# A change to a kernel

A Trainium2 kernel in raw Bass. Each change is traced through the code before it is run; then its result is given, and at the end why.

## The inputs

From the reference program:

~~~python
D_MODEL = 1024
BATCH = 1
SEQ = 1024
DEPTH = 1
GRID_W = 64
CTX_LEN = 256
HEAD_DIM = 64
ATTN_WIDTH = D_MODEL // 2
N_Q_HEADS = ATTN_WIDTH // HEAD_DIM
N_KV_HEADS = N_Q_HEADS // 4
Q_PER_KV = N_Q_HEADS // N_KV_HEADS
KV_WIDTH = N_KV_HEADS * HEAD_DIM
WINDOW = 128
BLOCK = 128
ROPE_BASE = 10000.0
RWKV_WIDTH = D_MODEL // 2
RWKV_HEAD_DIM = 64
RWKV_HEADS = RWKV_WIDTH // RWKV_HEAD_DIM
DECAY_LORA = 32
ICLR_LORA = 32
GATE_LORA = 96
RWKV_IN_WIDTH = 3 * RWKV_WIDTH + DECAY_LORA + ICLR_LORA + GATE_LORA
SHORT_CONV = 3
N_BRANCHES = 2
IN_WIDTH = ATTN_WIDTH + 2 * KV_WIDTH + RWKV_IN_WIDTH + N_BRANCHES * D_MODEL
D_FF = 4 * D_MODEL
N_MOD = 6
NORM_EPS = 1e-6
LNX_EPS = 1e-5 * RWKV_HEAD_DIM
IN_SPLITS = [ATTN_WIDTH, ATTN_WIDTH + KV_WIDTH, ATTN_WIDTH + 2 * KV_WIDTH,
             ATTN_WIDTH + 2 * KV_WIDTH + RWKV_IN_WIDTH]
DEPTH_2 = 2
SGU_HEADS = 4
SGU_HEAD_DIM = 64
SGU_W = SGU_HEADS * SGU_HEAD_DIM
CHUNK = 128
FNET_GROUPS = 4
FNET_GROUP_DIM = 64
V_DIM = 128
def setup_inputs(seed=0):
    out = dict(first_inputs(seed))
    for name, value in second_inputs(seed + 1).items():
        if name != "x":
            out[name + "_2"] = value
    return out
def setup_inputs(seed=0):
    import zlib
    import numpy as np
    out = dict(_drawn_inputs(seed))
    spreads = {}
    factors = {'ctx': 4.329,
     'norm1_g': 3.337,
     'sink': 64.0,
     'decay_w0': 3.139,
     'decay_w2': 3.361,
     'k_k': 8.0,
     'k_a': 2.74,
     'lnx_w': 8.0,
     'lnx_b': 8.0,
     'ctx_2': 7.539,
     'c_ctx_2': 3.0,
     'b_ada_2': 4.355,
     'sgu_norm_2': 8.0,
     'b_sgu_2': 8.0,
     'q_lora_norm_2': 8.0,
     'kv_lora_norm_2': 8.0,
     'q_norm_2': 8.0,
     'k_norm_2': 8.0}
    for name, (base, spread) in spreads.items():
        noise = np.random.default_rng([zlib.crc32(name.encode()), seed]).standard_normal(out[name].shape)
        drawn = base * np.exp(spread * noise) if base else spread * noise
        out[name] = jnp.asarray(drawn.astype(out[name].dtype))
    for name, factor in factors.items():
        out[name] = (out[name] * factor).astype(out[name].dtype)
    return out
~~~

## The kernel

This version passes the check below. Parts that the changes do not touch are left out, as marked.

~~~python
from contextlib import ExitStack
import numpy as np
import concourse.bass as bass
from concourse import mybir
F32 = mybir.dt.float32
I32 = mybir.dt.int32
U32 = mybir.dt.uint32
F32R = mybir.dt.float32r
ALU = mybir.AluOpType
ACT = mybir.ActivationFunctionType
AX = mybir.AxisListType
P = 128
D = 1024
KT = D // P
L = 1024
C = 256
T = L + C
CHUNKS = [(0, 512), (512, 512), (1024, 256)]
LAT = CHUNKS[:2]
HD = 64
NQ = 8
WQ, WKV, WRW = 512, 128, 1696
# ... lines 23 to 30 left out
    def sb(self, name, shape, dt=F32):
        return self.stack.enter_context(self.nc.sbuf_tensor(f"{self.name}_{name}", shape, dt))
    def ps(self, name, shape, dt=F32):
        return self.stack.enter_context(self.nc.psum_tensor(f"{self.name}_{name}", shape, dt))
    def sem(self, name):
        self.sems.append(self.nc.alloc_semaphore(name=f"{self.name}_{name}"))
        return self.sems[-1]
    def slots(self, name, n=2):
        return [self.sem(f"{name}{b}") for b in range(n)]
# ... lines 40 to 45 left out
    def __init__(self, eng, sem, i=None, per=0):
        self.eng, self.sem, self.i, self.per, self.n = eng, sem, i, per, 0
# ... lines 48 to 51 left out
    def close(self):
        assert self.i is None or self.n == self.per, f"{self.n} links, not {self.per}"
# ... lines 54 to 74 left out
    def multiply(self, pe, b, ordinal, rhs, kt, spans, ps, rows=P):
# ... lines 76 to 87 left out
            def _(act):
                for k in range(x.shape[1]):
                    nc.scalar.activation(hi[:, k], x[:, k], ACT.Copy).then_inc(hi_done, 1)
            @block.vector
            def _(dve):
                for k in range(x.shape[1]):
                    dve.wait_ge(hi_done, k + 1)
                    nc.vector.tensor_tensor(lo[:, k], x[:, k], hi[:, k].bitcast(F32), ALU.subtract)
# ... lines 96 to 98 left out
    STEPS = 6 * D // W
    def __init__(self, nc, s, ident, conds, w_ada, b_ada, mod, banks, pt):
        self.nc, self.ident, self.conds, self.w_ada, self.b_ada = nc, ident, conds, w_ada, b_ada
        self.mod, self.banks, self.pt, self.slots = mod, banks, pt, len(banks)
        self.cond_sb, self.silu_sb = s.sb("cond", [P, KT, 2]), s.sb("silu_sb", [P, KT, 2])
        self.bias = s.sb("bias", [P, 6 * KT, 2])
# ... lines 105 to 153 left out
        ps, pt = s.ps("ps", [P, 3, 512]), s.ps("pt", [P, 512])
# ... lines 155 to 157 left out
            def _(sp):
                m.load_small(sp)
                m.load(sp)
            @block.scalar
            def _(act):
                m.silu(act)
                with act.Fori(0, m.STEPS // m.slots) as i:
                    for b in range(m.slots):
                        m.read_out(act, b, i)
            @block.tensor
            def _(pe):
                pe.wait_ge(m.silu_done, 1)
                with pe.Fori(0, m.STEPS // m.slots) as i:
                    for b in range(m.slots):
                        m.multiply(pe, b, i)
                m.turn(pe)
            @block.vector
            def _(dve):
                m.add_bias(dve)
def load_transposed(nc, name, ident, src, dst, tokens, beside=()):
    TURNS = tokens // P // 2
    with Stage(nc, name) as s:
        rows = s.sb("rows", [P, 2, D])
        ps = s.ps("ps", [P, 2, KT, P])
# ... lines 182 to 185 left out
            def _(sp):
                with sp.Fori(0, TURNS) as i:
                    for b in range(2):
                        sp.wait_ge(turned[b], i)
                        sp.dma_start(rows[:, b], src[bass.ds((i * 2 + b) * P, P), :]).then_inc(full[b], 16)
            @block.gpsimd
            def _(pool):
                for to, dram in beside:
                    pool.dma_start(to, dram).then_inc(others_loaded, 16)
                if beside:
                    pool.wait_ge(others_loaded, 16 * len(beside))
# ... lines 197 to 206 left out
            def _(act):
                with act.Fori(0, TURNS) as i:
                    act.wait_ge(turned[0], i + 1)
                    nc.scalar.activation(dst[:, :, bass.ds(i * 2 * P, P)], ps[:, 0], ACT.Copy).then_inc(free[0], 1)
            @block.vector
            def _(dve):
                with dve.Fori(0, TURNS) as i:
                    dve.wait_ge(turned[1], i + 1)
                    nc.vector.tensor_copy(dst[:, :, bass.ds(i * 2 * P + P, P)], ps[:, 1]).then_inc(free[1], 1)
# ... lines 216 to 226 left out
        ps = s.ps("ps", [P, len(spans), 512])
        g_loaded, squared, summed, mean_done = s.sem("g"), s.sem("squared"), s.sem("summed"), s.sem("mean")
        rooted, gain_done = s.sem("rooted"), s.sem("gain")
        inv_done, scaled_done, out_done, chain_sem = s.sem("inv"), s.sem("scaled"), s.sem("out"), s.sem("chain")
        with nc.Block() as block:
            @block.sync
            def _(sp):
                if g_vec is not None:
                    with nc.allow_non_contiguous_dma("a vector into columns"):
                        sp.dma_start(g[:], g_vec.rearrange("(k p) -> p k", p=P)).then_inc(g_loaded, 16)
# ... lines 237 to 262 left out
            def _(pe):
                for m, (n, c0, w) in enumerate(spans):
                    for k in range(KT):
                        pe.wait_ge(squared, m * KT + k + 1)
                        nc.tensor.matmul(ps[:, m, 0:w], ones, sq[:, (m * KT + k) % 2, 0:w], start=(k == 0),
                                         stop=(k == KT - 1)).then_inc(summed, 1)
# ... lines 269 to 311 left out
            def _(sp):
                sp.dma_start(by_tiles(dram), src).then_inc(stored, 16)
                sp.wait_ge(stored, 16)
def load_matrix(nc, name, dram, dst):
    with Stage(nc, name) as s:
        loaded = s.sem("loaded")
        with nc.Block() as block:
            @block.sync
            def _(sp):
                sp.dma_start(dst[:], dram).then_inc(loaded, 16)
                sp.wait_ge(loaded, 16)
# ... lines 323 to 329 left out
        ps = s.ps("ps", [P, 3, 512])
        pr = s.ps("pr", [P, 2, 512])
        pv = s.ps("pv", [P, 2, 512])
        loaded, mul_done = s.sem("loaded"), s.slots("mul")
        w = SplitWeights(nc, s, KT, mul_done, 1)
        raw_done, rot_done, rot_read = s.sem("raw"), s.sem("rot"), s.sem("rot_read")
        cos_done, v_done, v_read, chain_sem = s.sem("cos"), s.sem("v"), s.sem("v_read"), s.sem("chain")
# ... lines 337 to 353 left out
            def _(pool):
                for m in range(NT):
                    w.split(pool, m % 2, m // 2, full=32 * (m // 2 + 1) if m < 4 else 80)
# ... lines 357 to 410 left out
        ps = s.ps("ps", [P, 2, 2, 512])
# ... lines 412 to 415 left out
            def _(sp):
                with sp.Fori(0, NT // 2) as i:
                    for b in range(2):
                        w.load(sp, b, i, by_tiles(w_gl)[:, :, bass.ds(i * (2 * P) + b * P, P)])
            @block.gpsimd
            def _(pool):
                with pool.Fori(0, NT // 2) as i:
                    for b in range(2):
                        w.split(pool, b, i)
            @block.tensor
            def _(pe):
                with pe.Fori(0, NT // 2) as i:
                    for b in range(2):
                        pe.wait_ge(ps_free[b], i)
                        w.multiply(pe, b, i, h, KT, LAT, ps[:, b])
# ... lines 431 to 442 left out
def project_rwkv(nc, name, h, w_rw, conv_w, rkv, lora_a, lora_b):
    NT = 14
    with Stage(nc, name) as s:
        cw = s.sb("cw", [P, 3, NT])
        raw = s.sb("raw", [P, 2, T + 4])
        ps = s.ps("ps", [P, 2, 3, 512])
# ... lines 449 to 451 left out
        chain_sem = s.sem("chain")
        SEQS = [(1, 0, L), (L + 3, L, C)]
        with nc.Block() as block:
# ... lines 455 to 469 left out
            def _(pool):
                with pool.Fori(0, 7) as i:
                    for b in range(2):
                        w.split(pool, b, i)
# ... lines 474 to 482 left out
            def copy_out(act, b, rows):
                for (r0, t0, n) in ((1, 0, 512), (513, 512, 512), (L + 3, L, C)):
                    ev = nc.scalar.activation(raw[0:rows, b, r0:r0 + n], ps[0:rows, b, t0 // 512, 0:n], ACT.Copy)
                ev.then_inc(ps_free[b], 1)
            @block.scalar
            def _(act):
                act.wait_ge(zeroed, 1)
                with act.Fori(0, 6) as i:
                    for b in range(2):
                        act.wait_ge(ps_full[b], i + 1)
                        act.wait_ge(conv_done[b], i)
                        copy_out(act, b, P)
                for b, rows in ((0, P), (1, 32)):
                    act.wait_ge(ps_full[b], 7)
                    act.wait_ge(conv_done[b], 6)
                    copy_out(act, b, rows)
            def convolve(dve, chain, b, rows, dst, weight, done):
                for r0, t0, n in SEQS:
                    out = dst(t0, n)
                    chain(nc.vector.tensor_scalar(out, raw[0:rows, b, r0 - 1:r0 - 1 + n], weight(0), None, ALU.mult))
                    chain(nc.vector.scalar_tensor_tensor(out, raw[0:rows, b, r0:r0 + n], weight(1), out,
                                                         ALU.mult, ALU.add))
                    ins = nc.vector.scalar_tensor_tensor(out, raw[0:rows, b, r0 + 1:r0 + 1 + n], weight(2), out,
                                                         ALU.mult, ALU.add)
                ins.then_inc(done, 1)
            @block.vector
            def _(dve):
                nc.vector.memset(raw[:], 0.0).then_inc(zeroed, 1)
                dve.wait_ge(cw_loaded, 96)
                with dve.Fori(0, 6) as i:
                    chain = Chain(dve, chain_sem, i, 8)
                    for b in range(2):
                        dve.wait_ge(ps_free[b], i + 1)
                        m = i * 2 + b
                        convolve(dve, chain, b, P, lambda t0, n: rkv[:, bass.ds(m, 1), t0:t0 + n].rearrange(
                            "p a t -> p (a t)"), lambda j: cw[:, j, bass.ds(m, 1)], conv_done[b])
                    chain.close()
                chain = Chain(dve, chain_sem)
                chain.n = 48
                for b, rows, dst in ((0, P, lora_a), (1, 32, lora_b)):
# ... lines 523 to 677 stand in the diff
        kvec, g2 = s.sb("kvec", [P, 4]), s.sb("g2", [96, 512])
        kk, ones64, kk_stored = s.sb("kk", [P, 4, T]), s.sb("ones64", [P, P]), s.sem("kk_stored")
        sq, rs = s.sb("sq", [P, 2, 512]), s.sb("rs", [P, 2, 512])
        hg, gout = s.sb("hg", [96, L]), s.sb("gout", [P, 2, L])
        ps, pg = s.ps("ps", [P, 2, 512]), s.ps("pg", [P, 2, 2, 512])
        loaded, scaled, squared, summed, clamped = (s.sem("loaded"), s.sem("scaled"), s.sem("squared"),
                                                    s.sem("summed"), s.sem("clamped"))
        rooted, keys_done, lora_done, chain_sem = s.sem("rooted"), s.sem("keys"), s.sem("lora"), s.sem("chain")
        g_ready, g_done, g_copied = s.sem("g_ready"), s.sem("g_done"), s.sem("g_copied")
        g_stored = s.slots("g_stored")
        with nc.Block() as block:
            @block.sync
            def _(sp):
# ... lines 691 to 693 left out
                sp.dma_start(ones64[:], cst["ones64"]).then_inc(loaded, 16)
# ... lines 695 to 737 left out
            def _(dve):
                chain = Chain(dve, chain_sem)
# ... lines 740 to 742 left out
                def scale(q):
# ... lines 744 to 767 left out
    def at(self, i, *name, ahead=0):
        return i * len(self.names) + (ahead * len(self.names) + self.names.index(name) + 1)
# ... lines 770 to 772 left out
RCH = 64
HALF_E = 0.5 * float(np.exp(-0.5))
def recurrence(nc, name, eye, masks, reset, lora_w, ka, rkv, kk, lora_in, S, y, turns, first_token, w):
# ... lines 776 to 790 left out
    with Stage(nc, name) as s:
# ... lines 792 to 812 left out
        with nc.Block() as block:
# ... lines 814 to 976 left out
            def _(dve):
# ... lines 978 to 992 left out
                def queries(i, ahead, d):
# ... lines 994 to 996 left out
                    for q, src in enumerate((kk[:, :, t], rkv[:, 0:4, t])):
                        last = nc.vector.tensor_tensor(b["kr"][:, :, :, q], src.rearrange("p m (h i) -> p m h i", i=RCH),
# ... lines 999 to 1104 left out
        S = s.sb("S", [P, 2, 4, RCH])
# ... lines 1106 to 1119 left out
                def _(pool):
                    nc.gpsimd.memset(lora_w[:], 0.0).then_inc(started, 1)
# ... lines 1122 to 1165 left out
        pm, pv, pb, pa = s.ps("pm", [P, 512]), s.ps("pv", [P, 512]), s.ps("pb", [P, 512]), s.ps("pa", [P, 2, 512])
        loaded, zeroed, g_loaded, vec_done = s.sem("loaded"), s.sem("zeroed"), s.slots("g_loaded"), s.sem("vec")
# ... lines 1168 to 1171 left out
        chain_sem = s.sem("chain")
        yr, ones64, yr_stored = s.sb("yr", [P, 2, 512]), s.sb("ones64", [P, P]), s.slots("yr_stored")
        px, py = s.ps("px", [P, 2, 512]), s.ps("py", [P, 512])
        side = beside(s, [px[:, b] for b in range(2)], py)
# ... lines 1176 to 1179 left out
            def _(pool):
                nc.gpsimd.memset(lora_w[:], 0.0).then_inc(zeroed, 1)
                side.load_small(pool)
                side.load(pool)
# ... lines 1184 to 1281 left out
        ps = s.ps("ps", [P, 2, len(spans), 512])
# ... lines 1283 to 1286 left out
            def _(sp):
                with sp.Fori(0, tiles // 2) as i:
                    for b in range(2):
                        w.load(sp, b, i, source(i * 2 + b))
            @block.gpsimd
            def _(pool):
                with pool.Fori(0, tiles // 2) as i:
                    for b in range(2):
                        w.split(pool, b, i)
            @block.tensor
            def _(pe):
                with pe.Fori(0, tiles // 2) as i:
                    for b in range(2):
                        pe.wait_ge(ps_free[b], i)
                        w.multiply(pe, b, i, rhs, kt, spans, ps[:, b])
            @block.vector
            def _(dve):
                with dve.Fori(0, tiles // 2) as i:
                    for b in range(2):
                        dve.wait_ge(ps_full[b], i + 1)
                        read_out(i * 2 + b, ps[:, b]).then_inc(ps_free[b], 1)
# ... lines 1308 to 1324 left out
        ps = s.ps("ps", [P, 2, 2, 2, 512])
# ... lines 1326 to 1363 left out
            def _(pool):
                with pool.Fori(0, KT // 2) as i:
                    for b in range(2):
                        own = flat(out[:, bass.ds(i * 2 + b, 1)])
                        pool.wait_ge(read[b], i * 2 + 2)
                        nc.gpsimd.tensor_tensor(own, own, part[:, b], ALU.add).then_inc(added[b], 1)
# ... lines 1370 to 1376 left out
        ps = s.ps("ps", [P, 2, 2, 512])
# ... lines 1378 to 1399 left out
            def _(pool):
                tiles(pool, lambda b, q, i: w.split(pool, b, up_no(q, i)),
                      lambda b, q, i: w.split(pool, b, down_no(q, i)))
# ... lines 1403 to 1454 left out
        ps, pv = s.ps("ps", [P, 2, 3, 512]), s.ps("pv", [P, 2, 512])
        w_full, v_loaded, mul_done, read = s.slots("w_full"), s.sem("v_loaded"), s.sem("mul"), s.sem("read")
        v_done, v_read, sums, eps_done, rooted, inv_done = (s.sem("v_done"), s.sem("v_read"), s.sem("sums"),
                                                            s.sem("eps"), s.sem("rooted"), s.sem("inv"))
# ... lines 1459 to 1523 left out
        norm, bias = s.sb("norm", [P, 2]), s.sb("bias", [P, 2, P])
        z = s.sb("z", [P, 2, 2, P])
        pT, pz = s.ps("pT", [P, 4, P]), s.ps("pz", [P, 2, 512])
        loaded, turned, copied, mixed, z_done, done = (s.sem("loaded"), s.sem("turned"), s.sem("copied"),
                                                       s.sem("mixed"), s.sem("z"), s.sem("done"))
# ... lines 1529 to 1553 left out
            def _(act):
                act.wait_ge(turned, 1)
                nc.scalar.activation(wT[:], pT[:], ACT.Copy).then_inc(copied, 1)
# ... lines 1557 to 1575 left out
        pz, py = s.ps("pz", [P, 2, 512]), s.ps("py", [P, 4, 512])
        loaded, d_full = s.sem("loaded"), s.slots("d_full")
# ... lines 1578 to 1612 left out
            def _(act):
                for t in range(rows):
                    act.wait_ge(z_done, t + 1)
                    nc.scalar.activation(Z[:, t].rearrange("p m j c -> p (m j c)"), pz[:, t % 2], ACT.Copy
                                         ).then_inc(z_read, 1)
# ... lines 1618 to 1628 left out
def latent_norm(nc, name, ones, x, tiles, width, vec, spans):
    units = [(t0, n) for t0, n in spans]
    with Stage(nc, name) as s:
        g = s.sb("g", [P, tiles])
        sq, rs = s.sb("sq", [P, tiles, 512]), s.sb("rs", [P, 512])
        ps = s.ps("ps", [P, 512])
        loaded, squared, summed, eps_done, rooted, done, chain_sem = (
            s.sem("loaded"), s.sem("squared"), s.sem("summed"), s.sem("eps"), s.sem("rooted"), s.sem("done"),
            s.sem("chain"))
        with nc.Block() as block:
            @block.sync
            def _(sp):
                with nc.allow_non_contiguous_dma("a vector into columns"):
                    sp.dma_start(g[:], vec.rearrange("(k p) -> p k", p=P)).then_inc(loaded, 16)
# ... lines 1643 to 1660 left out
            def _(dve):
                chain = Chain(dve, chain_sem)
                dve.wait_ge(loaded, 16)
                for q, (t0, n) in enumerate(units):
# ... lines 1665 to 1671 left out
                    for k in range(tiles):
                        own = x[:, k, t0:t0 + n]
                        last = nc.vector.scalar_tensor_tensor(own, own, g[:, k:k + 1], rs[:, 0:n], ALU.mult, ALU.mult)
                    last.then_inc(done, 1)
def heads_qk(nc, name, cst, ones, latent, kt, w_nope, w_rope, shared, norm, spans, nope, rope, spare):
    units = [(t0, n, m) for t0, n in spans for m in range(MH // 2)]
    NU = len(units)
    W = 512
# ... lines 1680 to 1684 left out
        raw, side = s.sb("raw", [P, 2, W]), s.sb("side", [P, 2, W])
# ... lines 1686 to 1688 left out
        loaded, table_full = s.sem("loaded"), s.slots("table_full")
# ... lines 1690 to 1692 left out
        inv_done, side_done, rope_out = s.sem("inv"), s.sem("side"), s.sem("rope_out")
        chain_sem = s.sem("chain")
# ... lines 1695 to 1828 left out
        ps = s.ps("ps", [P, 2, 512])
        loaded, done, read = s.sem("loaded"), s.sem("done"), s.sem("read")
        with nc.Block() as block:
            @block.sync
            def _(sp):
                sp.dma_start(w[:], w_ukv.rearrange("p (h c) -> p h c", h=MH)[:, :, NOPE:]).then_inc(loaded, 16)
# ... lines 1835 to 1843 left out
            def _(act):
                for t in range(T // P):
                    act.wait_ge(done, t + 1)
                    nc.scalar.activation(v[:, t], ps[:, t % 2], ACT.Copy).then_inc(read, 1)
def attend(nc, name, ident, q_nope, q_rope, k_nope, k_rope, v, q0, blocks, k0, mixT):
    NK = T - k0
# ... lines 1850 to 1852 left out
    TURNS, U = blocks // 2, 2 * MH
    SC = QK ** -0.5
    with Stage(nc, name) as s:
        qn, qr = s.sb("qn", [P, 2, MH, P]), s.sb("qr", [P, 2, 2, P])
        prob, probT = s.sb("prob", [P, 2, NK]), s.sb("probT", [P, nt, P])
        nmax, total, inv = s.sb("nmax", [P, 2]), s.sb("total", [P, 2]), s.sb("inv", [P, 2])
        out = s.sb("out", [P, 2, MH * VD])
        pS, pT = s.ps("pS", [P, 3 * 512]), s.ps("pT", [P, 12, P])
        pO, pY = s.ps("pO", [P, 512]), s.ps("pY", [P, MH, P])
        staged, turned_out = s.slots("staged"), s.slots("turned_out")
# ... lines 1863 to 1865 left out
        s_full, max_done, sums, t_done = s.sem("s_full"), s.sem("max"), s.sem("sums"), s.sem("t_done")
        copied_a, copied_v, pv_done, o_done, y_copied = (s.sem("copied_a"), s.sem("copied_v"), s.sem("pv"),
                                                         s.sem("o"), s.sem("y_copied"))
        chain_sem = s.sem("chain")
        with nc.Block() as block:
# ... lines 1871 to 1879 left out
            def _(pe):
                with pe.Fori(0, TURNS) as i:
                    def scores(u):
# ... lines 1883 to 1895 left out
                    def turn(u):
# ... lines 1897 to 1899 left out
                        for j in range(nt):
                            tr = nc.tensor.transpose(pT[:, j], prob[:, u % 2, j * P:(j + 1) * P], ident)
                        tr.then_inc(t_done, 1)
                    def weigh(u):
# ... lines 1904 to 1911 left out
                    def turn_out(b):
                        pe.wait_ge(o_done, i * U + (b + 1) * MH)
                        pe.wait_ge(y_copied, i * 2 + b)
                        for h in range(MH):
                            tr = nc.tensor.transpose(pY[:, h], out[:, b, h * VD:(h + 1) * VD], ident)
# ... lines 1917 to 1927 left out
            def _(act):
                with act.Fori(0, TURNS) as i:
                    for u in range(U):
                        p = u % 2
                        act.wait_ge(max_done, i * U + u + 1)
                        nc.scalar.activation(prob[:, p], pS[:, 0:NK], ACT.Exp, bias=nmax[:, p:p + 1], scale=SC,
                                             accum_out=total[:, p:p + 1]).then_inc(sums, 1)
                        act.wait_ge(t_done, i * U + u + 1)
                        act.wait_ge(pv_done, i * U + u)
                        if nt > SPLIT:
                            nc.scalar.activation(probT[:, SPLIT:nt], pT[:, SPLIT:nt], ACT.Copy).then_inc(copied_a, 1)
                        else:
                            nc.scalar.activation(nmax[:, p:p + 1], nmax[:, p:p + 1], ACT.Copy).then_inc(copied_a, 1)
            @block.vector
            def _(dve):
                with dve.Fori(0, TURNS) as i:
                    chain = Chain(dve, chain_sem, i, (3 if LEAD else 2) * U)
                    def outputs(u):
                        b, h, p = u // MH, u % MH, u % 2
                        dve.wait_ge(pv_done, i * U + u + 1)
                        nc.vector.tensor_scalar(out[:, b, h * VD:(h + 1) * VD], pO[:, 0:VD], inv[:, p:p + 1], None,
                                                ALU.mult).then_inc(o_done, 1)
                    def copy_out(b):
                        dve.wait_ge(turned_out[b], i + 1)
                        nc.vector.tensor_copy(mixT[:, 4:8, bass.ds((i * 2 + b) * P + q0, P)], pY[:]
                                              ).then_inc(y_copied, 1)
                    for u in range(U):
# ... lines 1955 to 1958 left out
                        dve.wait_ge(s_full, i * U + u + 1)
                        chain(nc.vector.tensor_reduce(nmax[:, p:p + 1], pS[:, LEAD:NK], AX.X, ALU.max, negate=True))
                        if LEAD:
                            nc.vector.tensor_scalar(nmax[:, p:p + 1], nmax[:, p:p + 1], lead[:, p:p + 1], SC, ALU.min,
                                                    ALU.mult).then_inc(max_done, 1)
                        else:
                            nc.vector.tensor_scalar(nmax[:, p:p + 1], nmax[:, p:p + 1], SC, None, ALU.mult
                                                    ).then_inc(max_done, 1)
                        if u:
                            outputs(u - 1)
                        if u == MH + 1:
                            copy_out(0)
                        dve.wait_ge(sums, i * U + u + 1)
                        chain(nc.vector.reciprocal(inv[:, p:p + 1], total[:, p:p + 1]))
                        dve.wait_ge(t_done, i * U + u + 1)
                        nc.vector.tensor_copy(probT[:, 0:SPLIT], pT[:, 0:SPLIT]).then_inc(copied_v, 1)
                    outputs(U - 1)
                    copy_out(1)
                    chain.close()
def col(mod, n, j=0):
    return mod[:, n * KT:(n + 1) * KT, j]
def first_mixers(nc, cst, ident, ones, a, scratch, mod, next_mod):
    w_in = a["w_in"][0]
    c_rw = WQ + 2 * WKV
    def sb(stack, name, shape, dt=F32):
        return stack.enter_context(nc.sbuf_tensor(name, shape, dt))
    modulation(nc, "b1_mod", ident, (a["c"][0], a["c_ctx"]), a["w_ada"][0], a["b_ada"][0], mod)
    with ExitStack() as recur:
        lora_in = sb(recur, "lora_in", [65, T])
        y = sb(recur, "y", [P, 4, L])
        rkv = sb(recur, "rkv", [P, 12, T])
        with ExitStack() as with_h:
            lora_a, lora_b = flat(y[:])[:, 0:T], flat(y[:])[0:32, T:2 * T]
            h = sb(with_h, "h_hi", [P, KT, T], F32R), sb(with_h, "h_lo", [P, KT, T], F32R)
            x0 = flat(rkv[:])[:, 0:KT * L].rearrange("p (k t) -> p k t", k=KT)
            c0 = flat(rkv[:])[:, KT * L:KT * T].rearrange("p (k t) -> p k t", k=KT)
            load_transposed(nc, "load_x", ident, a["x"][0], x0, L)
            load_transposed(nc, "load_ctx", ident, a["ctx"][0], c0, C)
            norm_modulate(nc, "norm1", ones, [(x0, 0, L, h, col(mod, 0), col(mod, 1)),
# ... lines 1998 to 2006 stand in the diff
                           lora_in, scratch["g"])
        with ExitStack() as with_k:
            kk = sb(with_k, "kk", [P, 4, T])
            run_recurrences(nc, "rec", cst, ident, rkv, kk, scratch["kk"], lora_in, a["decay_w0"][0], a["decay_w2"][0],
                            a["iclr_a0"][0], a["iclr_a2"][0], a["k_a"][0], y)
        recurrence_outputs(nc, "rec_out", cst, rkv, lora_in, a["iclr_a0"][0], a["iclr_a2"][0], a["k_a"][0],
                           a["r_k"][0], a["lnx_w"][0], a["lnx_b"][0], scratch["g"], y, scratch["yr"],
                           lambda *args: Modulation(nc, args[0], ident, (a["c_2"][0], a["c_ctx_2"]), a["w_ada_2"][0],
                                                    a["b_ada_2"][0], next_mod, *args[1:]))
def first_rest(nc, ident, ones, a, scratch, mod, xT):
    def sb(stack, name, shape, dt=F32):
        return stack.enter_context(nc.sbuf_tensor(name, shape, dt))
# ... lines 2019 to 2034 left out
E_N, FE = 16, 512
FT = FE // P
def store_rows(nc, name, ident, src, tokens, dram):
    rows = tokens // P
    with Stage(nc, name) as s:
        out = s.sb("out", [P, 2, D])
        ps = s.ps("ps", [P, 2, KT, P])
        turned, copied, stored = s.sem("turned"), s.sem("copied"), s.slots("stored")
        with nc.Block() as block:
            @block.tensor
            def _(pe):
                for t in range(rows):
                    if t >= 2:
                        pe.wait_ge(copied, t - 1)
                    for k in range(KT):
                        tr = nc.tensor.transpose(ps[:, t % 2, k], src[:, k, t * P:(t + 1) * P], ident)
                    tr.then_inc(turned, 1)
# ... lines 2052 to 2066 left out
def choose_tokens(nc, name, ident, hT, w_router, groups, idx, gain, h_dram, acc_dram, beside=None):
    rows = sum(g[1] for g in groups) // P
    N = rows * P
    CAP = max(g[2] for g in groups)
    with Stage(nc, name) as s:
        w = s.sb("w", [P, KT, E_N])
        aff = s.sb("aff", [P, rows, E_N])
        top, total = s.sb("top", [P, rows]), s.sb("total", [P, rows])
# ... lines 2075 to 2079 left out
        pT = s.ps("pT", [P, 3 * 512])
        ps = s.ps("ps", [P, 2, KT, P])
# ... lines 2082 to 2084 left out
        side = None if beside is None else beside(s, [pT[:, b * 512:(b + 1) * 512] for b in range(3)], banks[:, 3])
# ... lines 2086 to 2092 left out
        turned, copied, chosen, turned_back, chain_sem = (s.sem("turned"), s.sem("copied"), s.sem("chosen"),
                                                          s.sem("turned_back"), s.sem("chain"))
        with nc.Block() as block:
# ... lines 2096 to 2108 left out
            def _(pool):
                nc.gpsimd.memset(zero[:], 0.0).then_inc(zero_set, 1)
                if side is not None:
                    side.load_small(pool)
                    side.load(pool)
            @block.tensor
            def _(pe):
# ... lines 2116 to 2122 left out
                for t in range(rows):
                    tr = nc.tensor.transpose(pT[0:E_N, t * P:(t + 1) * P], aff[:, t], ident)
                tr.then_inc(turned, 1)
                for t in range(rows):
                    if t >= 2:
                        pe.wait_ge(row_copied, t - 1)
                    for k in range(KT):
                        tr = nc.tensor.transpose(ps[:, t % 2, k], hT[:, k, t * P:(t + 1) * P], ident)
# ... lines 2131 to 2192 left out
def run_experts(nc, name, ident, groups, idx, gain, h_dram, acc_dram, w_gate, w_up, w_down):
    caps = [g[2] for g in groups]
    offs = [sum(caps[:n]) for n in range(len(caps))]
    S = sum(caps)
# ... lines 2197 to 2199 left out
    U = len(UNITS)
# ... lines 2201 to 2207 left out
        pX, pY = s.ps("pX", [P, 2, 512]), s.ps("pY", [P, 2, 512])
# ... lines 2209 to 2341 left out
    TURNS = tokens // P // 2
# ... lines 2343 to 2345 left out
        ps = s.ps("ps", [P, 2, KT, P])
# ... lines 2347 to 2349 left out
            def _(sp):
                with sp.Fori(0, TURNS) as i:
                    for b in range(2):
                        sp.wait_ge(turned[b], i)
                        sp.dma_start(rows[:, b], src[bass.ds((i * 2 + b) * P, P), :]).then_inc(full[b], 16)
# ... lines 2355 to 2380 left out
    nm = f"l{layer}_"
    tokens = L if last else T
    spans = [x for x in CHUNKS if x[0] < tokens]
    def sb(stack, name, shape, dt=F32):
        return stack.enter_context(nc.sbuf_tensor(nm + name, shape, dt))
# ... lines 2386 to 2417 left out
        parts = [(xT, col(mod, 2), 0, L)] + ([] if last else [(cT, col(mod, 2, 1), L, C)])
# ... lines 2419 to 2442 left out
        def sb(name, shape):
            return stack.enter_context(nc.sbuf_tensor(name, shape, F32))
        ident, ones = sb("ident", [P, P]), sb("ones", [P, P])
# ... lines 2446 to 2472 left out
    inv = (10000.0 ** (-np.arange(16) / 16.0)).astype(f)
# ... lines 2474 to 2480 left out
    window = np.zeros((P, L // P, 2, P), f)
# ... lines 2482 to 2495 left out
    for nm, n in (("l", L), ("c", C)):
# ... lines 2497 to 2514 left out
    arrays, a, cst = {}, {}, {}
    for group, names in ((a, _INS), (cst, None)):
        values = constants() if names is None else {name: inputs[name] for name in names}
# ... lines 2518 to 2526 left out
~~~

## The check

Each version is built for the chip and then run in the instruction-level simulator with its race detector on. The run must end, and the outputs must be finite and agree with the reference within bounds. A version can fail by a data race, a semaphore race, a deadlock, NaN or inf, wrong values, a read of memory that it has not written, or a refusal by the build. The simulator fills memory that was never written with NaN and refuses most reads of bytes that still belong to an earlier tile.

## Change 1, to the kernel above

~~~diff
--- before.py
+++ after.py
@@ -523,155 +523,194 @@
                     dve.wait_ge(ps_free[b], 7)
                     convolve(dve, chain, b, rows, lambda t0, n: dst[0:rows, t0:t0 + n],
                              lambda j: cw[0:rows, j, 12 + b:13 + b], tail_conv)
-def window_attention(nc, name, cst, ident, qT, kT, v, kpad, vpad, sink, yT):
+def window_attention(nc, name, cst, ident, qT, kT, v, sink, yT):
     H = NQ
     SC = HD ** -0.5
-    NK = C + 3 * P
-    U = 2 * H
-    TURNS = L // P // 2
-    with Stage(nc, name) as s:
-        qs, ks, vs = s.sb("qs", [P, 2, 4, P]), s.sb("ks", [P, 2, NK]), s.sb("vs", [P, 2, 3, WKV])
-        window = s.sb("window", [P, L // P, 2, P])
+    NB = L // P
+    CT = C // P
+    STEPS = [(n, m) for n in range(NB) for m in range(4)]
+    heads = (0, 1)
+    def local(n):
+        return [t for t in (n - 1, n, n + 1) if 0 <= t < NB]
+    def keys(n, j):
+        ctx = [NB + t for t in range(CT)]
+        return ctx + local(n) if j == 0 else local(n) + ctx
+    def three_before(u):
+        return sum(len(local(n)) == 3 for n, _ in STEPS[:u])
+    def base(n, j):
+        return 0 if j == 0 else 1536 - P * len(keys(n, j))
+    with Stage(nc, name) as s:
+        window = s.sb("window", [P, 2, P])
         sk, nsk = s.sb("sk", [P, H]), s.sb("nsk", [P, H])
-        prob, probT = s.sb("prob", [P, 2, NK]), s.sb("probT", [P, 2, 5, P])
-        nmax, total, rest, inv = s.sb("nmax", [P, 2]), s.sb("total", [P, 2]), s.sb("rest", [P, 2]), s.sb("inv", [P, 2])
-        nm = s.sb("nm", [P, 2])
-        pS, pT = s.ps("pS", [P, 2, 1024]), s.ps("pT", [P, 8, P])
-        pO = s.ps("pO", [P, 512])
-        loaded, padded, ready = s.sem("loaded"), s.sem("padded"), s.sem("ready")
-        staged = s.slots("staged")
-        s_full, max_done = s.slots("s_full"), s.slots("max")
-        t_done, t_copied, pv_done, sums = s.slots("t_done"), s.slots("t_copied"), s.slots("pv"), s.slots("sums")
-        sums_read = s.slots("sums_read")
-        o_done, block_done, normed, chain_sem = s.slots("o"), s.slots("block_done"), s.slots("normed"), s.sem("chain")
-        def at(i, u):
-            return i * (U // 2) + u // 2
+        prob, probT = s.sb("prob", [P, 2, 2, 5 * P]), s.sb("probT", [P, 2, 10, P])
+        nmax, nm, shift, inv = (s.sb(x, [P, 2, 2]) for x in ("nmax", "nm", "shift", "inv"))
+        rest, total = (s.sb(x, [P, 4, 2]) for x in ("rest", "total"))
+        out = s.sb("out", [P, 2, H * HD])
+        pS, pO = s.ps("pS", [P, 2, 3 * 512]), s.ps("pO", [P, 2, 512])
+        pY = pO[:, :, P:3 * P].rearrange("p b (t i) -> p b t i", i=P)
+        loaded, ready, s_full, max_done, sums = (s.sem("loaded"), s.sem("ready"), s.sem("s_full"), s.sem("max"),
+                                                 s.slots("sums"))
+        t_done, rested, copied_a, copied_v, pv_done = (s.slots("t_done"), s.sem("rested"), s.sem("copied_a"),
+                                                       s.sem("copied_v"), s.sem("pv"))
+        side_done = s.sem("side")
+        o_done, turned_out, y_copied, chain_sem = s.sem("o"), s.sem("turned_out"), s.sem("y_copied"), s.sem("chain")
         with nc.Block() as block:
             @block.sync
             def _(sp):
-                sp.dma_start(window[:], cst["window"]).then_inc(loaded, 16)
+                sp.dma_start(window[:], cst["window"][:, 1]).then_inc(loaded, 16)
                 sp.dma_start(sk[:], sink.partition_broadcast(P)).then_inc(loaded, 16)
-            @block.gpsimd
-            def _(pool):
-                for x in (kpad[:, 0:P], kpad[:, P + L:], vpad[:, 0], vpad[:, L // P + 1]):
-                    nc.gpsimd.memset(x, 0.0).then_inc(padded, 1)
-                nc.gpsimd.tensor_copy(kpad[:, P:P + L], kT[:, 0:L]).then_inc(padded, 1)
-                nc.gpsimd.tensor_copy(vpad[:, 1:1 + L // P], v[:, 0:L // P]).then_inc(padded, 1)
-                for b in range(2):
-                    nc.gpsimd.tensor_copy(ks[:, b, 0:C], kT[:, L:T]).then_inc(padded, 1)
-                pool.wait_ge(padded, 8)
-                with pool.Fori(0, TURNS) as i:
-                    for b in range(2):
-                        n = i * 2 + b
-                        pool.wait_ge(block_done[b], i)
-                        nc.gpsimd.tensor_copy(qs[:, b], qT[:, :, bass.ds(n * P, P)]).then_inc(staged[b], 1)
-                        nc.gpsimd.tensor_copy(ks[:, b, C:NK], kpad[:, bass.ds(n * P, 3 * P)]).then_inc(staged[b], 1)
-                        nc.gpsimd.tensor_copy(vs[:, b], vpad[:, bass.ds(n, 3)]).then_inc(staged[b], 1)
             @block.tensor
             def _(pe):
-                with pe.Fori(0, TURNS) as i:
-                    def scores(u):
-                        b, h, p = u // H, u % H, u % 2
-                        if h == 0:
-                            pe.wait_ge(staged[b], i * 3 + 3)
-                        pe.wait_ge(sums[p], at(i, u))
-                        r = slice(h // 4 * 64, h // 4 * 64 + 64)
-                        nc.tensor.matmul(pS[:, p, 0:512], qs[r, b, h % 4], ks[r, b, 0:512], start=True, stop=True)
-                        nc.tensor.matmul(pS[:, p, 512:NK], qs[r, b, h % 4], ks[r, b, 512:NK], start=True, stop=True
-                                         ).then_inc(s_full[p], 1)
-                    def turn(u):
-                        p = u % 2
-                        pe.wait_ge(normed[p], at(i, u) + 1)
-                        if u:
-                            pe.wait_ge(t_copied[1 - p], at(i, u - 1) + 1)
-                        else:
-                            pe.wait_ge(t_copied[1], i * (U // 2))
-                        for j in range(5):
-                            tr = nc.tensor.transpose(pT[:, j], prob[:, p, j * P:(j + 1) * P], ident)
-                        tr.then_inc(t_done[p], 1)
-                    def values(u):
-                        b, h, p = u // H, u % H, u % 2
-                        pe.wait_ge(t_copied[p], at(i, u) + 1)
-                        if u:
-                            pe.wait_ge(o_done[1 - p], at(i, u - 1) + 1)
-                        else:
-                            pe.wait_ge(o_done[1], i * (U // 2))
-                        g = h // 4 * 64
-                        for j in range(5):
-                            val = v[:, L // P + j, g:g + 64] if j < 2 else vs[:, b, j - 2, g:g + 64]
-                            mm = nc.tensor.matmul(pO[0:HD, 0:P], val, probT[:, p, j], start=(j == 0), stop=(j == 4))
-                        mm.then_inc(pv_done[p], 1)
-                    scores(0)
-                    for u in range(U):
-                        if u + 1 < U:
-                            scores(u + 1)
-                        turn(u)
-                        if u:
-                            values(u - 1)
-                    values(U - 1)
+                def scores(u):
+                    n, m = STEPS[u]
+                    loc = local(n)
+                    if u >= 2:
+                        pe.wait_ge(copied_a, u - 1)
+                        pe.wait_ge(copied_v, u - 1)
+                    three = len(loc) == 3
+                    c0, l0 = L, loc[0] * P
+                    parts = [(0, 256, l0, 256), (1, 1024, l0 + (P if three else 0), 256), (0, 0, c0, C), (1, 1280, c0, C)]
+                    if three:
+                        parts = [(0, 512, l0 + 256, P)] + parts + [(1, 896, l0, P)]
+                    for j, col0, k, w in parts:
+                        r = slice(j * 64, j * 64 + 64)
+                        if col0 == 896:
+                            pe.wait_ge(side_done, three_before(u) + 1)
+                        mm = nc.tensor.matmul(pS[:, u % 2, col0:col0 + w], qT[r, m, n * P:(n + 1) * P], kT[r, k:k + w],
+                                              start=True, stop=True)
+                        if col0 == 512:
+                            mm.then_inc(side_done, 1)
+                    mm.then_inc(s_full, 1)
+                def turn(u):
+                    n, m = STEPS[u]
+                    for j in heads:
+                        pe.wait_ge(sums[j], u + 1)
+                        for k in range(len(keys(n, j))):
+                            c = base(n, j) + k * P
+                            tr = nc.tensor.transpose(pS[:, u % 2, c:c + P], prob[:, u % 2, j, k * P:(k + 1) * P], ident)
+                        tr.then_inc(t_done[j], 1)
+                def weigh(u):
+                    n, m = STEPS[u]
+                    pe.wait_ge(copied_a, u + 1)
+                    pe.wait_ge(copied_v, u + 1)
+                    if n:
+                        pe.wait_ge(y_copied, n)
+                    for j in heads:
+                        tiles = keys(n, j)
+                        first = 0 if j == 0 else 10 - len(tiles)
+                        for k, t in enumerate(tiles):
+                            mm = nc.tensor.matmul(pO[:, u % 2, j * HD:(j + 1) * HD], probT[:, u % 2, first + k],
+                                                  v[:, t, j * HD:(j + 1) * HD], start=(k == 0), stop=(k == len(tiles) - 1))
+                    mm.then_inc(pv_done, 1)
+                def turn_out(n):
+                    pe.wait_ge(o_done, 4 * n + 4)
+                    for t in range(4):
+                        tr = nc.tensor.transpose(pY[:, t // 2, t % 2], out[:, n % 2, t * P:(t + 1) * P], ident)
+                    tr.then_inc(turned_out, 1)
+                scores(0)
+                scores(1)
+                for u in range(len(STEPS)):
+                    turn(u)
+                    if u:
+                        weigh(u - 1)
+                    if u + 2 < len(STEPS):
+                        scores(u + 2)
+                    if u and u % 4 == 0:
+                        turn_out(u // 4 - 1)
+                weigh(len(STEPS) - 1)
+                turn_out(NB - 1)
             @block.scalar
             def _(act):
                 act.wait_ge(ready, 1)
-                with act.Fori(0, TURNS) as i:
-                    def exps(u):
-                        h, p = u % H, u % 2
-                        act.wait_ge(max_done[p], at(i, u) + 1)
-                        act.wait_ge(t_done[p], at(i, u))
-                        act.wait_ge(sums_read[p], at(i, u))
-                        nc.scalar.activation(rest[:, p:p + 1], sk[:, h:h + 1], ACT.Exp, bias=nm[:, p:p + 1])
-                        nc.scalar.activation(prob[:, p], pS[:, p, 0:NK], ACT.Exp, bias=nm[:, p:p + 1], scale=SC,
-                                             accum_out=total[:, p:p + 1]).then_inc(sums[p], 1)
-                    def copy(u):
-                        p = u % 2
-                        act.wait_ge(t_done[p], at(i, u) + 1)
-                        act.wait_ge(pv_done[p], at(i, u))
-                        nc.scalar.activation(probT[:, p], pT[:, 0:5], ACT.Copy).then_inc(t_copied[p], 1)
-                    exps(0)
-                    for u in range(U):
-                        if u + 1 < U:
-                            exps(u + 1)
-                        copy(u)
+                def exps(u):
+                    n, m = STEPS[u]
+                    p = u % 2
+                    act.wait_ge(max_done, u + 1)
+                    for j in heads:
+                        N, c = P * len(keys(n, j)), base(n, j)
+                        nc.scalar.activation(prob[:, p, j, 0:N], pS[:, p, c:c + N], ACT.Exp, bias=nm[:, p, j:j + 1],
+                                             scale=SC, accum_out=total[:, u % 4, j:j + 1]).then_inc(sums[j], 1)
+                    nc.scalar.activation(rest[:, u % 4], shift[:, p], ACT.Exp).then_inc(rested, 1)
+                def copy(u):
+                    n, m = STEPS[u]
+                    p = u % 2
+                    act.wait_ge(t_done[0], u + 1)
+                    if u >= 2:
+                        act.wait_ge(pv_done, u - 1)
+                    ins = nc.scalar.activation(probT[:, p, 0:4], pS[:, p, 0:512].rearrange("p (k t) -> p k t", t=P),
+                                               ACT.Copy)
+                    if len(local(n)) == 3:
+                        act.wait_ge(t_done[1], u + 1)
+                        ins = nc.scalar.activation(probT[:, p, 4:6], pS[:, p, 512:1024].rearrange(
+                            "p (k t) -> p k t", t=P)[:, 0:4:3], ACT.Copy)
+                    ins.then_inc(copied_a, 1)
+                exps(0)
+                exps(1)
+                for u in range(len(STEPS)):
+                    copy(u)
+                    if u + 2 < len(STEPS):
+                        exps(u + 2)
             @block.vector
             def _(dve):
+                chain = Chain(dve, chain_sem)
                 dve.wait_ge(loaded, 32)
                 nc.vector.tensor_scalar(nsk[:], sk[:], -1.0, None, ALU.mult).then_inc(ready, 1)
                 dve.wait_ge(ready, 1)
-                with dve.Fori(0, TURNS) as i:
-                    chain = Chain(dve, chain_sem, i, 4 * U)
-                    def maxima(u):
-                        b, h, p = u // H, u % H, u % 2
-                        dve.wait_ge(s_full[p], at(i, u) + 1)
-                        sides = pS[:, p, C:C + 512].rearrange("p (a k) -> p a k", k=256)[:, :, 0:P]
-                        chain(nc.vector.tensor_tensor(sides, sides, window[:, bass.ds(i * 2 + b, 1)].rearrange(
-                            "p o a k -> p (o a) k"), ALU.add))
-                        chain(nc.vector.tensor_reduce(nmax[:, p:p + 1], pS[:, p, 0:NK], AX.X, ALU.max, negate=True))
-                        nc.vector.tensor_scalar(nm[:, p:p + 1], nmax[:, p:p + 1], SC, nsk[:, h:h + 1],
-                                                ALU.mult, ALU.min).then_inc(max_done[p], 1)
-                    def invert(u):
-                        p = u % 2
-                        dve.wait_ge(sums[p], at(i, u) + 1)
-                        chain(nc.vector.tensor_tensor(inv[:, p:p + 1], total[:, p:p + 1], rest[:, p:p + 1], ALU.add))
-                        nc.vector.sem_inc(sums_read[p], 1)
-                        chain(nc.vector.reciprocal(inv[:, p:p + 1], inv[:, p:p + 1]))
-                        nc.vector.tensor_scalar(prob[:, p], prob[:, p], inv[:, p:p + 1], None, ALU.mult
-                                                ).then_inc(normed[p], 1)
-                    def outputs(u):
-                        b, h, p = u // H, u % H, u % 2
-                        dve.wait_ge(pv_done[p], at(i, u) + 1)
-                        nc.vector.tensor_copy(yT[h % 2 * HD:(h % 2 + 1) * HD, h // 2, bass.ds((i * 2 + b) * P, P)],
-                                              pO[0:HD, 0:P]).then_inc(o_done[p], 1)
-                        if h == H - 1:
-                            dve.wait_ge(o_done[p], at(i, u) + 1)
-                            nc.vector.sem_inc(block_done[b], 1)
-                    maxima(0)
-                    for u in range(U):
-                        invert(u)
-                        if u + 1 < U:
-                            maxima(u + 1)
-                        if u:
-                            outputs(u - 1)
-                    outputs(U - 1)
-                    chain.close()
+                def maxima(u):
+                    n, m = STEPS[u]
+                    p = u % 2
+                    dve.wait_ge(s_full, u + 1)
+                    for j in heads:
+                        tiles = keys(n, j)
+                        sides = [(tiles.index(t), t - n) for t in (n - 1, n + 1) if t in tiles and 0 <= t < NB]
+                        (k, way), c = sides[0], base(n, j)
+                        if len(sides) == 2:
+                            own = pS[:, p, c + k * P:c + k * P + 512].rearrange("p (a k) -> p a k", k=256)[:, :, 0:P]
+                            ins = nc.vector.tensor_tensor(own, own, window[:], ALU.add)
+                        else:
+                            own = pS[:, p, c + k * P:c + (k + 1) * P]
+                            ins = nc.vector.tensor_tensor(own, own, window[:, (way + 1) // 2], ALU.add)
+                    chain(ins)
+                    for j in heads:
+                        N, c = P * len(keys(n, j)), base(n, j)
+                        ins = nc.vector.tensor_reduce(nmax[:, p, j:j + 1], pS[:, p, c:c + N], AX.X, ALU.max, negate=True)
+                    chain(ins)
+                    chain(nc.vector.scalar_tensor_tensor(nm[:, p], nmax[:, p], SC, nsk[:, m::4], ALU.mult, ALU.min))
+                    nc.vector.tensor_tensor(shift[:, p], nm[:, p], sk[:, m::4], ALU.add).then_inc(max_done, 1)
+                def copy(u):
+                    dve.wait_ge(t_done[1], u + 1)
+                    if u >= 2:
+                        dve.wait_ge(pv_done, u - 1)
+                    nc.vector.tensor_copy(probT[:, u % 2, 6:10], pS[:, u % 2, 1024:1536].rearrange(
+                        "p (k t) -> p k t", t=P)).then_inc(copied_v, 1)
+                def outputs(u):
+                    n, m = STEPS[u]
+                    p = u % 2
+                    dve.wait_ge(rested, u + 1)
+                    chain(nc.vector.tensor_tensor(inv[:, p], total[:, u % 4], rest[:, u % 4], ALU.add))
+                    chain(nc.vector.reciprocal(inv[:, p], inv[:, p]))
+                    dve.wait_ge(pv_done, u + 1)
+                    nc.vector.tensor_tensor(
+                        out[:, n % 2].rearrange("p (j m i) -> p j m i", j=2, i=HD)[:, :, m],
+                        pO[:, p, 0:2 * HD].rearrange("p (j i) -> p j i", i=HD),
+                        inv[:, p].unsqueeze(2).to_broadcast([P, 2, HD]), ALU.mult).then_inc(o_done, 1)
+                def copy_out(n):
+                    dve.wait_ge(turned_out, n + 1)
+                    for b in range(2):
+                        ins = nc.vector.tensor_copy(yT[:, 2 * b:2 * b + 2, n * P:(n + 1) * P], pY[:, b])
+                    ins.then_inc(y_copied, 1)
+                maxima(0)
+                maxima(1)
+                for u in range(len(STEPS)):
+                    copy(u)
+                    if u:
+                        outputs(u - 1)
+                    if u and u % 4 == 0:
+                        copy_out(u // 4 - 1)
+                    if u + 2 < len(STEPS):
+                        maxima(u + 2)
+                outputs(len(STEPS) - 1)
+                copy_out(NB - 1)
 def prepare_recurrence(nc, name, cst, rkv, lora_a, lora_b, k_k, gate_g2, kk_dram, lora_in, g_dram):
     units = [(m, t0, n) for m in range(4) for t0, n in CHUNKS]
     with Stage(nc, name) as s:
@@ -1998,9 +2037,8 @@
                                               (c0, L, C, h, col(mod, 0, 1), col(mod, 1, 1))], a["norm1_g"][0])
             project_gates(nc, "gates", h, w_in[:, c_rw + WRW:], scratch["gates"])
             qT, kT, v = rkv[:, 0:4, 0:L], rkv[:, 4], rkv[:, 5].rearrange("p (t w) -> p t w", w=WKV)
-            kpad, vpad = rkv[:, 6], rkv[:, 7].rearrange("p (t w) -> p t w", w=WKV)
             project_qkv(nc, "qkv", cst, ident, h, w_in, qT, kT, v, flat(y[:]))
-            window_attention(nc, "window", cst, ident, qT, kT, v, kpad, vpad, a["sink"][0], y)
+            window_attention(nc, "window", cst, ident, qT, kT, v, a["sink"][0], y)
             store_columns(nc, "store_ya", y[:], scratch["ya"])
             project_rwkv(nc, "rkv", h, w_in[:, c_rw:c_rw + WRW], a["conv_w"][0], rkv, lora_a, lora_b)
         prepare_recurrence(nc, "keys", cst, rkv, lora_a, lora_b, a["k_k"][0], a["gate_g2"][0], scratch["kk"],
~~~

### Trace

1. Inventory, in diff order.
- Signature and index helpers: `kpad`, `vpad` and the padded block copies go. `STEPS` holds 32 pairs (n, m), each covering heads m and m+4.
- Allocation: `window` becomes [P,2,P]. `prob`, `probT` and the statistics are resized, and `out` and `shift` are new. PSUM is `pS` [P,2,1536] and `pO` [P,2,512], with `pY` a view of `pO` columns 128 to 383.
- Sync: `window` slice 1 is loaded. The gpsimd block is removed with `padded`, `staged` and `block_done`.
- Tensor: `scores`, `turn`, `weigh`, `turn_out`. Transposes now land in `pS`.
- Scalar: per-head `exps`, a `rest` exp, and `copy` of `probT` 0:4 and 4:6.
- Vector: `maxima`, `copy` of `probT` 6:10, `outputs`, `copy_out`.
- Call site: the two pads are dropped.

2. Space. `pS` is 2*1536*4 = 12288 bytes, six banks. `pO` is 4096 bytes, two banks. Together they are the full eight. In SBUF, `prob` and `probT` are 10240 bytes each and `out` 4096. The removed window rows, `qs`, `ks`, `vs` and old probabilities were larger (8192-1024 + 4096 + 5120 + 3072 + 10240). Both memories fit.

3. Score columns. At n=0, `local` is [0,1] with four key tiles. Head 0 has base 0: context in 0:256, local in 256:512. Head 1 has base 1024: local in 1024:1280, context in 1280:1536. At n=3, head 0 fills 0:640 and head 1 fills 896:1536. The matmuls at 512, 256, 1024, 0, 1280 and 896 cover exactly those columns. At n=7, tile 8 is a context tile, but `0 <= t < NB` excludes it from `sides`. No column is read unwritten.

4. Masks. For n=3 and head 0, k=2, so `own` covers 256:384 and 512:640. For head 1, k=0 gives 896:1024 and 1152:1280. These are tiles n-1 and n+1 in both orders. At the ends, `(way + 1) // 2` selects 0 for the previous tile and 1 for the next. Omitting the nonexistent padded blocks agrees with masking them. The constant's contents stand in left-out lines; slice 1 is an interior block.

5. Could the two row tiles of `scores` collide? Bank 1 of a slot takes head 0 at 512 (rows 0:64) and head 1 at 896 (rows 64:128). PSUM — Partial Sum Buffer in the Trainium skill says two row tiles may not write one bank together. Here the 512 matmul does `mm.then_inc(side_done, 1)`, and 896 waits for `three_before(u) + 1`. At u=4 that is 1, at u=5 it is 2, at u=27 it is 24. Banks 0 and 2 each belong to one head. That pair is ordered.

6. Slot reuse of `pS`. `scores(2)` waits `copied_a` >= 1 and `copied_v` >= 1; `scores(31)` waits 30 on both. Those copies follow the earlier exps and transposes. `s_full(u)` therefore also protects `nm`, `shift` and `prob` against readers of u-2. `total[:, u % 4]` is rewritten only after `maxima(u)`, which follows `outputs(u-4)` on Vector. These reuses hold.

7. `turn(u)` begins with `pe.wait_ge(sums[j], u + 1)` for j=0 only. What can Scalar be doing then? Its order is exp of head 0 with `sums[0]`, exp of head 1 with `sums[1]`, then `rest`. So as far as this wait shows, after the first increment the second exp may be running.
At u=4 (n=1), p=0. Scalar reads `pS[:, 0, 896:1536]`, whose first 128 columns are in bank 1. The tensor queue is cleared by `sums[0]` >= 5 and issues head 0's transposes at columns 0, 128, 256, 384 and 512. Column 512 starts bank 1.

8. Is there another edge between the write at 512:640 and the read at 896:1024? `max_done` precedes both. `sums[1]` >= 5 is waited on only in the j=1 trip, after the k=4 transpose of j=0. The `copied_a` and `t_done` of step u itself come later. No wait inside `turn(u)` orders them. The bytes differ, but bank and all four quadrants are the same. The PSUM page counts a TensorE write with a ScalarE read of one bank and quadrant as a collision even at disjoint columns. Four preceding transposes may delay the write in time, yet they are not an ordering. The pattern occurs at every u from 4 to 27; the end blocks avoid it because head 0 stops at 512.

9. The copies after the transposes. Scalar reads bank 0 after `t_done[0]`, while head 1's transposes use banks 1 and 2. It then waits `t_done[1]` before `[:, 0:4:3]`, tiles 512 and 896, which go to `probT` 4 and 5. Vector reads only bank 2, after `t_done[1]`. Head 1 uses indices 5 to 9 for five tiles and 6 to 9 for four. Banks and indices agree.

10. Sharing of `pO` and `pY`. Does `weigh(2)` overwrite unread output 0? It waits `copied_v` >= 3, which follows `outputs(0)` on Vector. `turn_out(0)` runs in trip 4 and waits `o_done` >= 4, so `outputs(3)` has finished reading. `weigh(4)` needs `y_copied` >= 1, which `copy_out(0)` supplies. In the last block, `turn_out(7)` waits 32 outputs. Start flags clear written bits only, and each head's accumulation ends before the next starts.

11. Possible deadlock at trip 4: tensor does `turn(4)`, `weigh(3)`, `scores(6)`, `turn_out(0)`. Vector does `copy(4)`, `outputs(3)`, `copy_out(0)`, `maxima(6)`. `scores(6)` needs copies up to 4, available before `copy_out(0)`. Scalar's `copy(4)` needs `t_done[0]` >= 5, `t_done[1]` >= 5 and `pv_done` >= 3. Progress continues, and the final trips stop creating steps beyond 31.

12. Arithmetic and operands. `nm` is min(-max*SC, -sink), `shift` adds the sink, and inverse totals now scale the output rather than the probabilities. `m::4` names heads m and m+4. `out` places them at j*256+m*64, so transposed tile t holds heads 2t and 2t+1, as `yT` expects. `outputs` has one PSUM tensor and one SBUF broadcast. `inv` is chained before use. No wrong value was found.

13. Weighing: indices, reuse and progress hold. The one open place is the first head's fifth transpose, a bank 1 write for which `turn(u)` itself shows no order against the second head's exp reading bank 1. First met at u=4, it forecasts a PSUM bank conflict. The doubt is whether the check reports it by missing order or only by actual overlap in time, since four transposes stand in front.

Verdict before the run: it fails with a data race (chance of passing: 42 in 100).

### Result

The version passed the check. It also gave the right result on a Trainium2 chip.

## Why change 1 passed

A near version failed with a data race:

~~~text
RaceCondition: Single-core race (core 0)
WRITE(window_total) without proper synchronization with prior op READ(window_total) which is DVE instruction #115, but this WRITE is only synchronized with DVE instructions through #113.
Prior Instruction I-3095 : DVE TensorTensor wait:S[window_rested]>=1 out=[dt.float32@window_inv_set:[[4, 128], [1, 2]]] in=[dt.float32@window_total_set:[[4, 128], [1, 2]], dt.float32@window_rest_set:[[4, 128], [1, 2]]] op=AluOpType.add  update:S[window_chain]++1
[cut]
~~~

From that version to this one (the hunks that bear on the fault; 3 others are left out):

~~~diff
--- before.py
+++ after.py
@@ -542,5 +544,6 @@
         sk, nsk = s.sb("sk", [P, H]), s.sb("nsk", [P, H])
         prob, probT = s.sb("prob", [P, 2, 2, 5 * P]), s.sb("probT", [P, 2, 10, P])
-        nmax, nm, shift, rest, total, inv = (s.sb(x, [P, 2, 2]) for x in ("nmax", "nm", "shift", "rest", "total", "inv"))
+        nmax, nm, shift, inv = (s.sb(x, [P, 2, 2]) for x in ("nmax", "nm", "shift", "inv"))
+        rest, total = (s.sb(x, [P, 4, 2]) for x in ("rest", "total"))
         out = s.sb("out", [P, 2, H * HD])
         pS, pO = s.ps("pS", [P, 2, 3 * 512]), s.ps("pO", [P, 2, 512])
@@ -622,6 +630,6 @@
                         N, c = P * len(keys(n, j)), base(n, j)
                         nc.scalar.activation(prob[:, p, j, 0:N], pS[:, p, c:c + N], ACT.Exp, bias=nm[:, p, j:j + 1],
-                                             scale=SC, accum_out=total[:, p, j:j + 1]).then_inc(sums[j], 1)
-                    nc.scalar.activation(rest[:, p], shift[:, p], ACT.Exp).then_inc(rested, 1)
+                                             scale=SC, accum_out=total[:, u % 4, j:j + 1]).then_inc(sums[j], 1)
+                    nc.scalar.activation(rest[:, u % 4], shift[:, p], ACT.Exp).then_inc(rested, 1)
                 def copy(u):
                     n, m = STEPS[u]
@@ -680,5 +688,5 @@
                     p = u % 2
                     dve.wait_ge(rested, u + 1)
-                    chain(nc.vector.tensor_tensor(inv[:, p], total[:, p], rest[:, p], ALU.add))
+                    chain(nc.vector.tensor_tensor(inv[:, p], total[:, u % 4], rest[:, u % 4], ALU.add))
                     chain(nc.vector.reciprocal(inv[:, p], inv[:, p]))
                     dve.wait_ge(pv_done, u + 1)
~~~

The easiest break is the reuse of the softmax sums. Vector's trip u runs `copy(u)`, `outputs(u - 1)`, then `maxima(u + 2)`. Thus `max_done` for step u+2 rises before `outputs(u)` has read its total.

With two slots, Scalar's `exps(u + 2)` could then write `total[:, p]` over the value that `outputs(u)` still needed. The near version's message names this pair: a write of `window_total` against the read in I-3095, DVE #115, with ordering only through #113. `rest[:, p]` had the same exposure (likely; the message does not name it).

Here the slots are `total[:, u % 4]` and `rest[:, u % 4]`. Step u+4 writes only after `maxima(u + 4)`, which Vector runs in trip u+2. The read in `outputs(u)` was in trip u+1 and was chained. For example, slot 0 of step 0 is read in trip 1 and released to step 4 in trip 2. The rule comes from the message and the code.

`side_done` separately orders the two row tiles' writes into bank 1. The PSUM page requires that order; no shown run isolates it.

The trace in hindsight. Steps 7 and 8 missed a semaphore edge between the transpose at column 512 and the second head's exp from column 896. Step 13 turned "no order" into a forecast of failure. The PSUM page speaks of simultaneous access.

Printed code rules that out by an order: Scalar runs both exps of step u before `copy(u - 1)`, and Tensor waits `copied_a` >= u in `scores(u + 1)`, ahead of `turn(u)`. That kept them apart. It is an ordering, not a timing margin, and it holds on every schedule.

Step 6 closed `total` correctly but briefly, never asking what two slots would do. The counts in steps 2, 5 and 9 recount correctly.

To carry over. When a software pipeline runs two steps ahead, count slots from the last delayed reader to the signal that releases the next writer. For a bank shared at disjoint bytes, look for the edge in waits that the same engine passed earlier in its queue before ranking an order as missing.
